# A change to a kernel

A Trainium2 kernel in raw Bass. Each change is traced through the code before it is run; then its result is given, and at the end why.

## The inputs

From the reference program:

~~~python
D_MODEL = 1024
BATCH = 1
SEQ = 512
DEPTH = 2
CHUNK = 64
N_MIXERS = 2
EPS = 1e-6
RET_HEADS = 4
RET_QK_DIM = D_MODEL // RET_HEADS
RET_V_DIM = 2 * D_MODEL // RET_HEADS
RET_QK_WIDTH = RET_HEADS * RET_QK_DIM
RET_WIDTH = RET_HEADS * RET_V_DIM
ROPE_BASE = 10000.0
ATT_HEADS = 16
ATT_HEAD_DIM = 2 * D_MODEL // ATT_HEADS
ATT_WIDTH = ATT_HEADS * ATT_HEAD_DIM
LEFT_CHUNKS = 8
BAND = (LEFT_CHUNKS + 1) * CHUNK
MAX_REL = 2 * CHUNK
N_RET_LAYERS = (DEPTH + 1) // 2
N_ATT_LAYERS = DEPTH // 2
DEPTH_2 = 1
D_MIX = 1024
GDN_HEADS = 4
GDN_HEAD_DIM = 128
GDN_WIDTH = 512
GDN_CONV = 4
GDN_CHUNK = 64
DSA_HEADS = 4
DSA_HEAD_DIM = 64
DSA_WIDTH = 256
DSA_Q_RANK = 256
DSA_KV_RANK = 128
IDX_HEADS = 4
IDX_DIM = 64
DSA_TOPK_MAX = 256
Q_BLOCK = 128
CONV_CH = 256
CONV_WIDTH = 31
MEM_LEN = 256
XA_HEADS = 4
XA_HEAD_DIM = 128
XA_WIDTH = 512
D_FF = 4 * D_MODEL
N_IN = 3 * GDN_WIDTH + GDN_WIDTH + 2 * GDN_HEADS + DSA_Q_RANK + DSA_KV_RANK + IDX_DIM + IDX_HEADS + 2 * CONV_CH
def setup_inputs(seed=0):
    out = dict(first_inputs(seed))
    for name, value in second_inputs(seed + 1).items():
        if name != "x":
            out[name + "_2"] = value
    return out
def setup_inputs(seed=0):
    import zlib
    import numpy as np
    out = dict(_drawn_inputs(seed))
    spreads = {}
    factors = {'att_q_g': 6.611,
     'att_k_g': 7.118,
     'norm_mix_2': 3.734,
     'gdn_norm_2': 8.0,
     'dsa_q_norm_2': 8.0,
     'dsa_k_norm_2': 8.0,
     'conv_dw_b_2': 6.028,
     'conv_ln_g_2': 28.724,
     'conv_ln_b_2': 22.474,
     'norm_mem_2': 8.0,
     'norm_cross_2': 8.0,
     'xa_q_norm_2': 8.0,
     'xa_k_norm_2': 8.0,
     'norm_mlp_2': 12.751}
    for name, (base, spread) in spreads.items():
        noise = np.random.default_rng([zlib.crc32(name.encode()), seed]).standard_normal(out[name].shape)
        drawn = base * np.exp(spread * noise) if base else spread * noise
        out[name] = __import__('jax').numpy.asarray(drawn.astype(out[name].dtype))
    for name, factor in factors.items():
        out[name] = (out[name] * factor).astype(out[name].dtype)
    return out
~~~

## The kernel

This version passes the check below. Parts that the changes do not touch are left out, as marked.

~~~python
from contextlib import ExitStack
import numpy as np
import concourse.bass as bass
from concourse import mybir
ALU = mybir.AluOpType
ACT = mybir.ActivationFunctionType
AX = mybir.AxisListType
F32 = mybir.dt.float32
F32R = mybir.dt.float32r
I32 = mybir.dt.int32
P = 128
D = 1024
S = 512
KT = D // P
NT = S // P
# ... lines 16 to 18 left out
RH, RQK, RV = 4, 256, 512
AH, AD = 16, 128
# ... lines 21 to 28 left out
RING = 4
# ... lines 30 to 68 left out
    def done(self, name=None):
        self.count += 1
        if name is not None:
            self.marks[name] = (self.count, self.loop)
        return self.sem, 1
# ... lines 74 to 80 left out
    def at(self, name, i=None):
        value, loop = self.known.get(name, (1, None))
        if loop is None:
            return self.sem, value
        per, start, first = self.known["loop " + loop]
        return self.sem, (i - first) * per + value
# ... lines 87 to 95 left out
def build(nc, ins, out, known):
    ctx = ExitStack()
    with ctx:
        def sb(name, shape, dt=F32, where=ctx):
            return where.enter_context(nc.sbuf_tensor(name, shape, dt))
        def sem(name):
            return ctx.enter_context(nc.semaphore(name))
# ... lines 103 to 115 left out
        hh = sb("hh", [P, KT, S], F32R)
        hl = sb("hl", [P, KT, S], F32R)
# ... lines 118 to 124 left out
        wh = sb("wh", [P, RING, KT, P], F32R)
        wl = sb("wl", [P, RING, KT, P], F32R)
# ... lines 127 to 133 left out
        acc = [ctx.enter_context(nc.psum_tensor(f"acc{b}", [P, S], F32)) for b in range(2)]
        sc = [ctx.enter_context(nc.psum_tensor(f"sc{b}", [P, S], F32)) for b in range(2)]
        ob = [ctx.enter_context(nc.psum_tensor(f"ob{b}", [P, S], F32)) for b in range(2)]
        st = ctx.enter_context(nc.psum_tensor("st", [P, S], F32))
        bc = ctx.enter_context(nc.psum_tensor("bc", [P, S], F32))
        raw_full = [sem(f"raw_full{s}") for s in range(RING)]
        high_done = sem("high_done")
        split_done = sem("split_done")
        unit_used = sem("unit_used")
# ... lines 143 to 151 left out
        PE = Steps(sem("tensor_steps"), known.get("PE", {}))
        AC = Steps(sem("scalar_steps"), known.get("AC", {}))
        V = Steps(sem("vector_steps"), known.get("V", {}))
        G = Steps(sem("gpsimd_steps"), known.get("G", {}))
        VG = Steps(sem("gate_sums"), known.get("VG", {}))
        PA = Steps(sem("ada_products"), known.get("PA", {}))
# ... lines 158 to 160 left out
        def at(name, shape, offset, dt=F32):
            size = 4
            for n in shape[1:]:
                size *= n
            assert offset + size <= REGION, (name, offset + size)
            return nc.alloc_sbuf_tensor_at(name, shape, dt, offset=region + offset)
        KB = 1024
        Yh = at("Yh", [P, 16, S], 0, F32R)
        Yl = at("Yl", [P, 16, S], 32 * KB, F32R)
        W = 64 * KB
        ada_w0 = [at(f"ada_w0{n}", [P, KT, S], n * 16 * KB) for n in range(4)]
        ADA_PART = [(1, 0), (0, 0), (1, 4), (0, 4)]
        ada_g0 = at("ada_g0", [P, KT, D], 0)
        x_tok = at("x_tok", [P, NT, D], W)
        ada_accg = at("ada_accg", [P, D], W + 39 * KB)
        ada_acc1 = at("ada_acc1", [P, 3 * D], W)
        ada_w1 = at("ada_w1", [P, 2, 3 * D], W + 12 * KB)
        q_ = at("ret_q", [P, 2, S], W)
        k_ = at("ret_k", [P, 2, S], W + 4 * KB)
# ... lines 180 to 185 stand in the diff
        sin_ = at("sin", [P, S], W + 37 * KB)
        ang = at("ang", [P, S], W + 24 * KB)
        pos = at("pos", [P, S], W + 26 * KB, I32)
        o_ = [q_[:, 0, :], q_[:, 1, :], k_[:, 0, :], k_[:, 1, :]]
        aq = at("att_q", [P, 2, S], W)
        ak = at("att_k", [P, 2, S], W + 4 * KB)
# ... lines 192 to 198 stand in the diff
        ph = at("mix_first_high", [P, KT, S], W, F32R)
        pl = at("mix_first_low", [P, KT, S], W + 16 * KB, F32R)
# ... lines 201 to 284 left out
        KOFF = [0, 512, 896, 1152]
        U = {}
# ... lines 287 to 293 left out
        def product(e, bank, u, c, rhs_high, rhs_low, start=True, stop=True, k1=KT, inputs=None, late=None, hook=None):
            s = c % RING
            e.wait_ge(split_done, u + 1)
            for k in range(k1):
                if inputs is not None:
                    e.wait_ge(*V.at(f"{inputs}h{k}"))
                if late is not None and late[0] == k:
                    e.wait_ge(*late[1])
# ... lines 302 to 305 left out
                if k == k1 - 1:
                    last.then_inc(unit_used, 1)
                if hook is not None:
                    hook(k)
        def feat(e, bank, u, c, inputs=None):
            product(e, bank, u, c, lambda k: hh[:, k, :], lambda k: hl[:, k, :], inputs=inputs)
        def pair(e, u, c, inputs=None, free=None, high=None, low=None, hooks={}):
# ... lines 313 to 316 left out
            for n, (b, k) in enumerate(order):
# ... lines 318 to 320 left out
                if k == 0:
                    e.wait_ge(split_done, u + b + 1)
# ... lines 323 to 329 left out
                if k == KT - 1:
                    last.then_inc(unit_used, 1)
        def tok(e, u, c, tag, free, lh=hh, ll=hl, tiles=NT, between=None, banks=acc):
            s = c % RING
            assert s % 2 == 0
            e.wait_ge(split_done, u + 2)
            for t in range(tiles):
                if t % 2 == 0:
                    e.wait_ge(*free[t // 2])
                o = banks[t // 2][:, (t % 2) * 256:(t % 2 + 1) * 256].rearrange("p (a n) -> p a n", a=2)
                for k in range(KT):
                    h, l = lh[:, k, t * P:(t + 1) * P], ll[:, k, t * P:(t + 1) * P]
                    e.matmul(o, h, wh[:, s:s + 2, k, :], start=(k == 0), stop=False)
                    e.matmul(o, h, wl[:, s:s + 2, k, :], start=False, stop=False)
                    last = e.matmul(o, l, wh[:, s:s + 2, k, :], start=False, stop=(k == KT - 1))
                if t == tiles - 1:
                    last.then_inc(unit_used, 2)
                elif t % 2 == 1:
                    last.then_inc(*PE.done(tag))
                if between is not None and t in between:
                    between[t]()
# ... lines 351 to 404 left out
        def norm_vector(e, tag, g, bias=None, xin=None, normed=None, hhi=None, hlo=None, n=S):
            xin, normed, hhi, hlo = (xT, hn, hh, hl) if xin is None else (xin, normed, hhi, hlo)
            e.wait_ge(*PE.at(f"{tag}bc"))
            def rest(k):
                e.wait_ge(*AC.at(f"{tag}hi{k}"))
                x, high = normed[:, k, :], hhi[:, k, :].bitcast(F32)
                if bias is None:
                    e.tensor_tensor(hlo[:, k, :], x, high, ALU.subtract).then_inc(*V.done(f"{tag}h{k}"))
                else:
                    e.scalar_tensor_tensor(out=hlo[:, k, :], in0=x, scalar=bias(k), in1=high,
                                           op0=ALU.add, op1=ALU.subtract).then_inc(*V.done(f"{tag}h{k}"))
# ... lines 416 to 431 left out
        def out_squares(e, tag, turns, tiles, before=None):
# ... lines 433 to 445 left out
        def flat_high(e, tag, name, j, g):
            e.wait_ge(*V.at(f"{name}x{j}"))
            e.activation(hh[:, j, :], xT[:, j, :], ACT.Copy, scale=sm(g, j, 1)).then_inc(*AC.done(f"{tag}hi{j}"))
        def flat_add(e, name, j):
            e.wait_ge(unit_used, U[name] + j + 1)
            bank = bc if name == "mix_out" and j == 0 else acc[j % 2]
            e.tensor_tensor(xT[:, j, :], bank[:, :], xT[:, j, :], ALU.add).then_inc(*V.done(f"{name}x{j}"))
        def flat_low(e, tag, j, g):
            e.wait_ge(*AC.at(f"{tag}hi{j}"))
            e.scalar_tensor_tensor(out=hl[:, j, :], in0=xT[:, j, :], scalar=sm(g, j, 1), in1=hh[:, j, :].bitcast(F32),
                                   op0=ALU.mult, op1=ALU.subtract).then_inc(*V.done(f"{tag}h{j}"))
        def out_tensor(e, tag, free, ready, gaps=None, between=None):
            c = U[tag]
            def turn(i):
                for half in range(2):
                    for b in range(2):
# ... lines 462 to 465 left out
                        product(e, ob[b], c + i * 4 + 2 * half + b, c + 2 * half + b,
                                lambda k: Yh[:, 8 * half + k, :], lambda k: Yl[:, 8 * half + k, :],
                                start=(half == 0), stop=(half == 1),
                                hook=None if between is None else lambda k: between(i, half, b, k))
# ... lines 470 to 478 left out
        def out_vector(e, tag, gate, between=None, sums=True):
# ... lines 480 to 482 left out
            with e.Fori(0, KT // 2) as i:
                V.enter(tag, i)
                for b in range(2):
                    x = xT[:, bass.ds(i * 2 + b, 1), :]
                    p = acc[b][:, :].unsqueeze(1)
                    e.wait_ge(unit_used, c + i * 4 + b + 3)
# ... lines 489 to 515 left out
        def _(e):
            def load(u, c, turn, src, k1=KT, n=P, col=0, k0=0):
                s = c % RING
                if c >= RING or not isinstance(turn, int):
                    e.wait_ge(split_done, u - RING + 1)
# ... lines 521 to 523 left out
            def load_ada0(n):
                part, k0 = ADA_PART[n]
                for j in range(KT // 2):
                    e.dma_start(ada_w0[n][:, 2 * j:2 * j + 2, :],
                                rows(ins["ada_w"][0], 2 * j, 2 * j + 2, part * D + k0 * P, S)).then_inc(ada_in[n][j], 16)
# ... lines 529 to 534 left out
            def load_ret(i, js):
                for j in js:
                    part, width, tile = columns_of[j]
# ... lines 538 to 591 left out
        def _(e):
            def split(s, turn, k1=KT):
                u = turn * RING + s
                e.wait_ge(raw_full[s], turn * 16 + 16)
                if not isinstance(turn, int):
                    e.wait_ge(unit_used, u - RING + 1)
                    e.sem_inc(slot_free, 1)
                e.tensor_scalar(wh[:, s, 0:k1, :], raw[:, s, 0:k1, :], 1.0, 1.0, ALU.mult, ALU.mult).then_inc(high_done, 1)
# ... lines 600 to 603 left out
                low.then_inc(split_done, 1)
# ... lines 605 to 612 left out
            def split_high(u):
                s = u % RING
                e.wait_ge(raw_full[s], u // RING * 16 + 16)
                e.wait_ge(unit_used, u - RING + 1)
                e.sem_inc(slot_free, 1)
                e.tensor_scalar(wh[:, s, :, :], raw[:, s, :, :], 1.0, 1.0, ALU.mult, ALU.mult).then_inc(high_done, 1)
            def split_low(u, half):
# ... lines 620 to 623 left out
                if half:
                    low.then_inc(split_done, 1)
# ... lines 626 to 652 left out
            e.wait_ge(unit_used, U["mix"] + len(MIX))
# ... lines 654 to 672 left out
        def _(e):
# ... lines 674 to 692 left out
            def ada_rows(n):
                e.wait_ge(*PA.at(f"rows{n}"))
                e.wait_ge(*(PA.at(f"cols{n - 2}") if n >= 2 else AC.at(f"n0ss{NT - 1}")))
                e.activation(sq[:, n % 2, :], sc[n % 2][:, :], ACT.Copy).then_inc(*AC.done(f"rows{n}"))
# ... lines 697 to 702 left out
            for k in range(KT):
# ... lines 704 to 708 left out
                e.activation(hh[:, k, :], hn[:, k, :], ACT.Identity, bias=mod[:, 0, 0, k:k + 1]).then_inc(*AC.done(f"n0hi{k}"))
            e.dma_start(dec[:, :], ins["decay"][0]).then_inc(decay_in, 16)
            e.dma_start(glev[:, :, :], ins["levels"].rearrange("p (l n) -> p l n", l=LEVELS)).then_inc(levels_in, 16)
            with e.Fori(0, RH) as i:
                AC.enter("ret_scalar", i)
                c = U["ret"] + i * 12
                e.wait_ge(*V.at("r_yl3", i - 1))
# ... lines 716 to 730 stand in the diff
                gate(0)
                gate(1)
                for n in range(4):
# ... lines 734 to 736 left out
                    e.activation((dg if n == 0 else sc[n % 2])[:, :], ob[n % 2][:, :], ACT.Square)\
# ... lines 738 to 745 left out
                e.wait_ge(*V.at("r_s3", i))
# ... lines 747 to 777 left out
            def att_evict(i, t, j):
                c = U["att"] + i * 8
                dst = (aq, ak)[j // 2][:, j % 2, :]
                e.wait_ge(unit_used, c + j + 1)
# ... lines 782 to 784 left out
                e.activation(dst, acc[j % 2][:, :], ACT.Copy,
                             scale=(qk_gain[:, 0:1] if j < 2 else 1.0)).then_inc(*AC.done(f"{t}qk{j}"))
# ... lines 787 to 794 stand in the diff
                    x = aS[:, h, QOFF[n]:QOFF[n] + (n + 1) * P]
                    r = h * 4 + n
# ... lines 797 to 802 left out
            def att_value(i, t, b):
                c = U["att"] + i * 8
# ... lines 805 to 812 stand in the diff
            e.wait_ge(*V.at("n1t0"))
            e.wait_ge(*V.at("mask"))
# ... lines 815 to 824 left out
            with e.Fori(1, AH // 2) as i:
                AC.enter("att_scalar", i, 1)
                att_evict(i, "a", 0)
                att_turned(i, "a", 0, (0, 1))
# ... lines 829 to 831 left out
                att_turned(i, "a", 0, (2, 3))
# ... lines 833 to 851 left out
            e.wait_ge(bias_in[0], 32 * (AH // 2 + 1))
            e.wait_ge(bias_in[1], 32 * (AH // 2))
# ... lines 854 to 861 left out
            def mix_high(k):
                e.wait_ge(*V.at(f"nmt{k}"))
                e.activation(hh[:, k, :], hn[:, k, :], ACT.Copy).then_inc(*AC.done(f"nmhi{k}"))
            def mix_evict(p):
                name, j = MIX[p]
                x = acc[p % 2]
                e.wait_ge(*(V.at(f"nms{p}") if p < 2 else (unit_used, U["mix"] + p + 1)))
# ... lines 869 to 1026 left out
            def dsa_probs(g, h, part):
                if g:
                    e.wait_ge(*PE.at("d_o0"))
                e.wait_ge(*PE.at(f"d_pt{g}{h}{part}"))
                a = 0
                for n in range(*TURNED[part]):
                    w_ = (NT - n) * P
                    e.activation(dP[:, h, KOFF[n]:KOFF[n] + w_], bc[:, a:a + w_], ACT.Copy)\
                     .then_inc(*AC.done(f"d_ptc{g}{h}{part}"))
# ... lines 1036 to 1074 left out
            for t in range(NT):
                e.wait_ge(*PE.at(f"g_vn{t}"))
                e.activation(gvn[:, t % 2, :, :], heads(sc[t % 2]), ACT.Copy).then_inc(*AC.done(f"g_vnc{t}"))
# ... lines 1078 to 1112 left out
            for h in range(XH):
                e.wait_ge(unit_used, U["xa_k"] + 1 + h)
# ... lines 1115 to 1117 left out
            def cross_values(j):
                e.wait_ge(unit_used, U["xa_v"] + 2 + 2 * j)
# ... lines 1120 to 1123 left out
            def cross_query(h):
                e.wait_ge(unit_used, U["xa_q"] + 1 + h)
# ... lines 1126 to 1165 left out
            for half in range(2):
                if half:
                    e.wait_ge(*PE.at("nfbc"))
                    e.activation(fscale[:, :], bc[:, :], ACT.Copy).then_inc(*AC.done("nfscale"))
                    e.wait_ge(unit_used, U["mlp_out0"] + 16)
                with e.Fori(0, 4) as i:
                    AC.enter(f"mlp{half}_scalar", i)
                    for j in range(4):
                        b = j % 2
                        e.wait_ge(unit_used, U[f"mlp_in{half}"] + j + 1 + i * 4)
# ... lines 1176 to 1186 left out
        def _(e):
# ... lines 1188 to 1210 left out
            def ada_turned(n):
                part, k0 = ADA_PART[n]
# ... lines 1213 to 1220 left out
            def first_unit(j, k0, k1):
                u = U["ret"] + j
                bank = (acc[0], acc[1], ob[0], ob[1])[j]
                e.wait_ge(split_done, u + 1)
                for k in range(k0, k1):
                    e.wait_ge(*V.at(f"n0h{k}"))
                    e.matmul(bank[:, :], wh[:, u % RING, k, :], hh[:, k, :], start=(k == 0), stop=False)
                    e.matmul(bank[:, :], wh[:, u % RING, k, :], hl[:, k, :], start=False, stop=False)
                    last = e.matmul(bank[:, :], wl[:, u % RING, k, :], hh[:, k, :], start=False, stop=(k == KT - 1))
                if k1 == KT:
                    last.then_inc(unit_used, 1)
# ... lines 1232 to 1244 left out
            ada_turned(3)
            first_unit(2, 0, 4)
# ... lines 1247 to 1252 stand in the diff
                    pair(e, c, U["ret"], None, [V.at(f"r_g{j + 2}", i - 1) for j in range(2)])
# ... lines 1254 to 1261 stand in the diff
                        e.wait_ge(*V.at(f"r_s{n - 2}", i))
                    for d in range(2):
                        last = e.matmul(sc[n % 2][:, 0:(NT - n) * P], k_[:, d, n * P:(n + 1) * P],
# ... lines 1265 to 1279 stand in the diff
                e.wait_ge(*V.at("r_ss3", i))
                turned_squares(e, dg, st, "r_cols3")
                e.wait_ge(*V.at("r_g1", i))
                feat(e, acc[1], c + 11, U["ret"] + 11)
# ... lines 1284 to 1319 left out
            for n in range(16, 24):
                last = e.matmul(sc[0][:, n:n + 1], ada_acc1[:, n * P:(n + 1) * P], ones[:, 0:1], start=True, stop=True)
            last.then_inc(*PE.done("ada1gate"))
            norm_spread(e, "n1")
            def att_scores(i, t, h, n):
# ... lines 1325 to 1331 left out
                e.matmul(sc[n % 2][:, 0:(n + 1) * P], aq[:, h, n * P:(n + 1) * P], ak[:, h, 0:(n + 1) * P],
                         start=True, stop=True).then_inc(*PE.done(f"{t}sc{h}{n}"))
            def att_turned(i, t, h, n):
                r = h * NT + n
# ... lines 1336 to 1344 stand in the diff
                last.then_inc(*PE.done(f"{t}pt{h}{n}"))
# ... lines 1346 to 1354 stand in the diff
                if n >= 2:
                    e.wait_ge(*V.at(f"{t}sum{n - 2}", i))
                turned_squares(e, sq[:, n % 2, :], (st, bc)[n % 2], f"{t}cols{n}")
            def att_qk(i, t, free, inputs=None):
# ... lines 1359 to 1367 left out
                for j in range(4):
# ... lines 1369 to 1372 left out
                    if t == "a":
# ... lines 1374 to 1381 left out
                        if j == 2:
                            att_values(i, t, 0)
                            att_turned(i, t, 1, 0)
                            att_turned(i, t, 1, 1)
                        if j == 3:
                            att_turned(i, t, 1, 2)
                            att_turned(i, t, 1, 3)
            def att_vg(i, t):
# ... lines 1390 to 1392 left out
                def values_and_spread():
                    if t == "a":
                        att_values(i, t, 1)
                    e.wait_ge(*V.at(f"{t}root", i))
                    spread(e, f"{t}bc0", c0=8)
                tok(e, c + 4, U["att"] + 4, f"{t}v", [AC.at(f"{t}qk2", i), AC.at(f"{t}qk3", i)],
                    between={0: last_sums, 1: values_and_spread})
                e.wait_ge(*V.at(f"{t}k0", i))
# ... lines 1401 to 1411 stand in the diff
            att_qk(0, "p", lambda j: V.at(f"ret_outx{KT - 1}"), "n1")
            att_vg(0, "p")
            with e.Fori(1, AH // 2) as i:
# ... lines 1415 to 1417 left out
                PE.leave(AH // 2 - 1)
            def last_scores():
                att_scores(AH // 2, "z", 1, 2)
# ... lines 1421 to 1433 stand in the diff
                    for b in range(2):
                        if half == 0:
                            e.wait_ge(*(V.at(f"att_outx{n + b - 2}") if n else V.at(f"ag{b}", AH // 2 - 1)))
                        if n == 0 and b == 0:
                            e.wait_ge(*ready[half])
# ... lines 1439 to 1447 stand in the diff
                e.wait_ge(*AC.at(f"att_outsq{KT - 1}"))
                columns(e, sq[:, 1, :], 0, False, "last", f"nmcols{KT - 1}")
# ... lines 1450 to 1563 left out
            for p in range(len(MIX)):
# ... lines 1565 to 1570 left out
                if p >= 4:
# ... lines 1572 to 1576 left out
                    product(e, acc[p % 2], u, u, lambda k: hh[:, k, :], lambda k: hl[:, k, :],
                            hook=second_index if p == 11 else None)
# ... lines 1579 to 1624 left out
            def dsa_scores(g, h, part):
                r0 = h * DD
                i = g * 2 + h
                if part:
                    e.wait_ge(*V.at(f"d_s{i}{part - 1}"))
# ... lines 1630 to 1636 left out
                last.then_inc(*PE.done(f"d_sc{i}{part}"))
            def dsa_transposes(g, h, part):
                e.wait_ge(*V.at(f"d_norm{g}{h}"))
                if part or h:
                    e.wait_ge(*AC.at(f"d_ptc{g}{h}{part - 1}" if part else f"d_ptc{g}02"))
# ... lines 1642 to 1648 left out
                last.then_inc(*PE.done(f"d_pt{g}{h}{part}"))
# ... lines 1650 to 1751 left out
            def mix_out_part(j, ks):
                u = U["mix_out"] + j
                for k in ks:
                    if k == 4:
                        e.wait_ge(split_done, u + 1)
# ... lines 1757 to 1762 left out
                    if k == 3:
                        last.then_inc(unit_used, 1)
# ... lines 1765 to 1815 left out
            def out_flat(name, ready, k1, between=None, late=None):
                e.wait_ge(*ready)
                for j in range(KT):
                    if name == "mix_out" and j < 3:
                        mix_out_part(j, range(4))
                    else:
                        bank = acc[j % 2] if name != "mix_out" else mix_bank[j]
                        if j >= 2:
                            e.wait_ge(*V.at(f"{name}x{j - 2}"))
                        product(e, bank, U[name] + j, U[name] + j, lambda k: Mh[:, k, :], lambda k: Ml[:, k, :], k1=k1,
                                late=late if j == 0 else None)
# ... lines 1827 to 1833 left out
            for h in range(XH):
                u = U["xa_k"] + h
                e.wait_ge(*AC.at(f"m{KT - 2 + h}" if h < 2 else f"x_k{h - 2}"))
                e.wait_ge(split_done, u + 1)
# ... lines 1838 to 1844 left out
                last.then_inc(unit_used, 1)
# ... lines 1846 to 1944 left out
        def _(e):
# ... lines 1946 to 1979 left out
            def ada_mod(n):
                part, k0 = ADA_PART[n]
# ... lines 1982 to 2014 left out
            with e.Fori(0, RH) as i:
                V.enter("ret_vector", i)
                c = U["ret"] + i * 12
                for a, x in ((0, q_), (2, k_)):
                    e.wait_ge(*AC.at(f"r_qk{a + 1}", i))
# ... lines 2020 to 2022 left out
                    step(e, e.tensor_tensor(t2, x2, sin_[:, :], ALU.mult), V)
                    e.tensor_tensor(x1, x1, cos_[:, :], ALU.mult).then_inc(*V.done())
# ... lines 2025 to 2035 stand in the diff
                                           op0=ALU.add, op1=ALU.mult).then_inc(*V.done(f"r_g{n}"))
                gate(0)
                gate(1)
                for n in range(1, 4):
                    e.wait_ge(*AC.at(f"r_sq{n}", i))
                    step(e, e.tensor_tensor(dg[:, :], dg[:, :], sc[n % 2][:, :], ALU.add), V, f"r_ss{n}")
                e.wait_ge(*PE.at("r_cols3", i))
                step(e, e.tensor_reduce(rs[:, 1, 0:NT], st[:, :].rearrange("p (t n) -> p t n", t=NT), AX.X, ALU.add), V)
                step(e, e.tensor_scalar(rs[:, 1, 0:NT], rs[:, 1, 0:NT], 1.0 / RV, EPS, ALU.mult, ALU.add), V)
# ... lines 2045 to 2048 left out
                def rest(n):
                    e.wait_ge(*AC.at(f"r_yh{n}", i))
                    e.tensor_tensor(Yl[:, bass.ds(i * 4 + n, 1), :], o_[n].unsqueeze(1),
                                    Yh[:, bass.ds(i * 4 + n, 1), :].bitcast(F32), ALU.subtract)\
# ... lines 2053 to 2072 left out
            def ret_out_add(n):
                e.wait_ge(unit_used, U["ret_out"] + n // 2 * 4 + n % 2 + 3)
# ... lines 2075 to 2110 left out
            def att_scores(i, t, h, n):
                x = aS[:, h, QOFF[n]:QOFF[n] + (n + 1) * P]
                r = h * 4 + n
                e.wait_ge(*PE.at(f"{t}sc{h}{n}", i))
# ... lines 2115 to 2129 left out
            def att_out_value(i, t, h):
                e.wait_ge(*PE.at(f"{t}o{h}", i))
                e.scalar_tensor_tensor(out=ay[:, h, :], in0=sc[h][:, :], scalar=0.5, in1=ag[:, h, :],
                                       op0=ALU.mult, op1=ALU.mult).then_inc(*V.done(f"{t}y{h}"))
            def att_low(pair, i, t, h):
                e.wait_ge(*AC.at(f"{t}yh{h}", i))
# ... lines 2136 to 2145 stand in the diff
                e.tensor_reduce(rs[:, 1, 4 * n:4 * n + 4], (st, bc)[n % 2][:, :].rearrange("p (t n) -> p t n", t=NT),
                                AX.X, ALU.add).then_inc(*V.done(f"{t}sum{n}"))
            def att_roots(i, t):
                e.wait_ge(*V.last())
                step(e, e.tensor_scalar(rs[:, 1, 0:16], rs[:, 1, 0:16], 1.0 / AD, EPS, ALU.mult, ALU.add), V)
                roots(e, 0, 16, f"{t}root")
                step(e, e.tensor_scalar(rs[:, 0, 0:8], rs[:, 0, 0:8], AD ** -0.5, None, ALU.mult), V)
# ... lines 2153 to 2158 left out
                                       op0=ALU.add, op1=ALU.mult).then_inc(*V.done(f"{t}g{h}"))
            def att_second(i, t):
# ... lines 2161 to 2166 stand in the diff
                att_normalize(i, t, 0)
                att_gate(i, t, 1)
# ... lines 2169 to 2175 left out
            att_second(0, "p")
            with e.Fori(1, AH // 2) as i:
# ... lines 2178 to 2187 stand in the diff
                att_key(i, "a", 0)
                att_low(i - 1, i, "a", 1)
# ... lines 2190 to 2198 stand in the diff
                                       op0=ALU.mult, op1=ALU.add).then_inc(*V.done(f"att_outx{n}"))
            def att_out_sum(n):
# ... lines 2201 to 2206 left out
            def first_low(n):
                e.wait_ge(*AC.at(f"nphi{n}"))
                e.scalar_tensor_tensor(out=pl[:, n, :], in0=xT[:, n, :], scalar=sm("norm_mix", n, 1),
                                       in1=ph[:, n, :].bitcast(F32), op0=ALU.mult, op1=ALU.subtract).then_inc(*V.done(f"nph{n}"))
# ... lines 2211 to 2221 left out
            def mix_low(k):
                e.wait_ge(*AC.at(f"nmhi{k}"))
                e.tensor_tensor(hl[:, k, :], hn[:, k, :], hh[:, k, :].bitcast(F32), ALU.subtract).then_inc(*V.done(f"nmh{k}"))
            def mix_scaled(p):
                e.wait_ge(*V.at("nmscale"))
                e.wait_ge(unit_used, U["mix"] + p + 1)
# ... lines 2228 to 2251 left out
            def conv_tap(j, k):
                w_ = small[:, cw + j * CONVW + CONVW - 1 - k:cw + j * CONVW + CONVW - k]
                if k == 0:
                    e.wait_ge(*V.at(f"c_in{j}"))
                    e.tensor_scalar(co[:, j, :], sc[j][:, :], w_, None, ALU.mult).then_inc(*V.done(f"c_{k}{j}"))
# ... lines 2257 to 2321 left out
            def bank(x):
# ... lines 2323 to 2339 left out
            def centre():
                e.wait_ge(*PE.at("c_mbc"))
                for j in range(2):
                    e.tensor_tensor(co[:, j, :], co[:, j, :], bc[:, :], ALU.subtract).then_inc(*V.done(f"c_centered{j}"))
# ... lines 2344 to 2427 left out
            e.wait_ge(unit_used, U["mix"] + len(MIX))
            for t in (2, 3, 0, 1):
                gdn_rows(t, "g_kq", sc + ob, gQKT, "g_QKT")
            def dsa_scores(g, h, part):
                i = g * 2 + h
                e.wait_ge(*PE.at(f"d_sc{i}{part}"))
                if g:
                    e.wait_ge(*PE.at(f"d_pt0{h}{(1, 2, 2)[part]}"))
                a = 0
                for n in range(*SCORES[part]):
# ... lines 2438 to 2441 left out
                    e.scalar_tensor_tensor(out=x, in0=st[:, a:a + w_], scalar=dsc[:, col:col + 1], in1=m,
                                           op0=ALU.mult, op1=ALU.add).then_inc(*V.done(f"d_s{i}{part}"))
# ... lines 2444 to 2517 left out
            def scaled(t):
                e.wait_ge(*PE.at(f"g_obc{t}"))
                e.scalar_tensor_tensor(out=goz[:, t, :, :], in0=goz[:, t, :, :], scalar=gc[:, 14, 0:1],
                                       in1=bank(sc[t % 2]), op0=ALU.mult, op1=ALU.mult).then_inc(*V.done(f"g_y{t}"))
            def low(t):
                e.wait_ge(*AC.at(f"g_hi{t}"))
                e.tensor_tensor(Ml[:, 0:GH, t * P:(t + 1) * P], goz[:, t, :, :],
                                Mh[:, 0:GH, t * P:(t + 1) * P].bitcast(F32), ALU.subtract).then_inc(*V.done(f"g_lo{t}"))
            for t in range(NT - 1):
                e.wait_ge(*PE.at(f"g_U{t}"))
                if t == 0:
                    e.tensor_copy(gst[0][:, :, :], bank(acc[0])).then_inc(*V.done("g_S0"))
# ... lines 2530 to 2739 left out
~~~

## The check

Each version is built for the chip and then run in the instruction-level simulator with its race detector on. The run must end, and the outputs must be finite and agree with the reference within bounds. A version can fail by a data race, a semaphore race, a deadlock, NaN or inf, wrong values, a read of memory that it has not written, or a refusal by the build. The simulator fills memory that was never written with NaN and refuses most reads of bytes that still belong to an earlier tile.

## Change 1, to the kernel above

~~~diff
--- before.py
+++ after.py
@@ -180,6 +180,10 @@
         v_ = at("ret_v", [P, NT, RV], W + 8 * KB)
         s_ = at("ret_gate", [P, 4, S], W + 16 * KB)
         t_ = at("ret_scores", [P, 10 * P], W + 24 * KB)
+        vh_ = at("ret_v_high", [P, NT - 1, RV], W + 8 * KB, F32R)
+        vl_ = at("ret_v_low", [P, NT - 1, RV], 24 * KB, F32R)
+        th_ = at("ret_scores_high", [P, 9 * P], 56 * KB, F32R)
+        tl_ = at("ret_scores_low", [P, 9 * P], W + 24 * KB, F32R)
         tmp = at("ret_tmp", [P, 2, S], W + 29 * KB)
         dec = at("ret_decay", [P, S], W + 33 * KB)
         cos_ = at("cos", [P, S], W + 35 * KB)
@@ -192,7 +196,11 @@
         av = at("att_v", [P, NT, 2 * AD], W + 8 * KB)
         ag = at("att_gate", [P, 2, S], W + 12 * KB)
         aS = at("att_scores", [P, 2, 10 * P], W + 16 * KB)
-        aP = at("att_probs_t", [P, 2, 10 * P], W + 26 * KB)
+        avh = at("att_v_high", [P, NT - 1, 2 * AD], W + 8 * KB, F32R)
+        avl = Yl[:, 14:16, :].rearrange("p h (t n) -> p h t n", t=NT)
+        aP = at("att_probs_t", [P, 10 * P], W + 26 * KB)
+        aPh = at("att_probs_high", [P, 9 * P], W + 26 * KB, F32R)
+        aPl = at("att_probs_low", [P, 9 * P], W + 31 * KB, F32R)
         ab = at("att_bias", [P, 2, S], W + 36 * KB)
         ay = at("att_y", [P, 2, S], W + 40 * KB)
         amax = sb("amax", [P, 3, 16])
@@ -716,15 +724,17 @@
                 for j, dst in enumerate((q_[:, 0, :], q_[:, 1, :], k_[:, 0, :], k_[:, 1, :])):
                     e.wait_ge(unit_used, c + j + 1)
                     e.activation(dst, (acc + ob)[j][:, :], ACT.Copy).then_inc(*AC.done(f"r_qk{j}"))
-                for n in range(2):
-                    for b in range(2):
-                        if b == 0:
-                            e.wait_ge(*PE.at(f"r_v{n}", i))
-                        else:
-                            e.wait_ge(unit_used, c + 6 + 2 * n)
-                        e.activation(v_[:, 2 * b:2 * b + 2, n * 256:(n + 1) * 256],
-                                     acc[b][:, :].rearrange("p (t n) -> p t n", t=2), ACT.Copy)\
-                         .then_inc(*AC.done(f"r_v{n}{b}"))
+                for t in (2, 3, 0, 1):
+                    if t % 2 == 0:
+                        e.wait_ge(*PE.at(f"r_v{t}", i))
+                    else:
+                        e.wait_ge(unit_used, c + 6 if t == 3 else c + 8)
+                    e.activation((v_ if t == 3 else vh_)[:, t, :], (acc + ob)[t][:, :], ACT.Copy)\
+                     .then_inc(*AC.done(f"r_v{t}"))
+                for n in range(3):
+                    part = slice(KOFF[n], KOFF[n] + (NT - n) * P)
+                    e.wait_ge(*V.at(f"r_s{n}", i))
+                    e.activation(th_[:, part], t_[:, part], ACT.Copy).then_inc(*AC.done(f"r_th_{n}"))
                 def gate(n):
                     e.wait_ge(unit_used, c + 9 + n)
                     e.activation(s_[:, n, :], acc[n % 2][:, :], ACT.Tanh, scale=0.5).then_inc(*AC.done(f"r_th{n}"))
@@ -787,8 +797,8 @@
             def att_turned(i, t, h, ns):
                 for n in ns:
                     e.wait_ge(*PE.at(f"{t}pt{h}{n}", i))
-                    e.activation(aP[:, h, KOFF[n]:KOFF[n] + (NT - n) * P], ob[n % 2][:, 0:(NT - n) * P],
-                                 ACT.Copy).then_inc(*AC.done(f"{t}pt{h}{n}"))
+                    e.activation((aP if n == NT - 1 else aPh)[:, KOFF[n]:KOFF[n] + (NT - n) * P],
+                                 ob[n % 2][:, 0:(NT - n) * P], ACT.Copy).then_inc(*AC.done(f"{t}pt{h}{n}"))
             def att_exp(i, t, h):
                 e.wait_ge(*V.at(f"{t}nm{h}", i))
                 for n in range(NT):
@@ -805,8 +815,12 @@
                 e.wait_ge(*(PE.at(f"{t}v", i) if b == 0 else (unit_used, c + 6)))
                 if t == "a" and b == 0:
                     e.wait_ge(*PE.at("ao1", i))
-                e.activation(av[:, 2 * b:2 * b + 2, :], acc[b][:, :].rearrange("p (t n) -> p t n", t=2),
-                             ACT.Copy).then_inc(*AC.done(f"{t}v{b}"))
+                if b == 0:
+                    e.activation(avh[:, 0:2, :], acc[0][:, :].rearrange("p (t n) -> p t n", t=2),
+                                 ACT.Copy).then_inc(*AC.done(f"{t}v0"))
+                else:
+                    e.activation(avh[:, 2, :], acc[1][:, 0:256], ACT.Copy).then_inc(*AC.done(f"{t}v2"))
+                    e.activation(av[:, 3, :], acc[1][:, 256:512], ACT.Copy).then_inc(*AC.done(f"{t}v1"))
             def att_gate(i, t, h):
                 e.wait_ge(unit_used, U["att"] + i * 8 + 7 + h)
                 e.activation(ag[:, h, :], acc[h][:, :], ACT.Tanh, scale=0.5).then_inc(*AC.done(f"{t}th{h}"))
@@ -1247,6 +1261,27 @@
             for j in range(3):
                 first_unit(j, 4, KT)
             first_unit(3, 0, KT)
+            def ret_values(i, u, c):
+                s0 = c % RING
+                def tile(t, bank, a, n):
+                    for k in range(KT):
+                        s, o = s0 + a, bank[:, a * P:(a + n) * P].rearrange("p (a n) -> p a n", a=n)
+                        h, l = hh[:, k, t * P:(t + 1) * P], hl[:, k, t * P:(t + 1) * P]
+                        e.matmul(o, h, wh[:, s:s + n, k, :], start=(k == 0), stop=False)
+                        e.matmul(o, h, wl[:, s:s + n, k, :], start=False, stop=False)
+                        last = e.matmul(o, l, wh[:, s:s + n, k, :], start=False, stop=(k == KT - 1))
+                    return last
+                e.wait_ge(split_done, u + 2)
+                for t in range(2):
+                    e.wait_ge(*AC.at(f"r_qk{t}", i))
+                    tile(t, acc[t], 0, 2)
+                e.wait_ge(split_done, u + 4)
+                e.wait_ge(*AC.at("r_qk2", i))
+                tile(2, ob[0], 0, 4).then_inc(*PE.done("r_v2"))
+                e.wait_ge(*AC.at("r_qk3", i))
+                tile(3, ob[1], 0, 4).then_inc(unit_used, 2)
+                tile(0, acc[0], 2, 2).then_inc(*PE.done("r_v0"))
+                tile(1, acc[1], 2, 2).then_inc(unit_used, 2)
             def ret_head(i):
                 c = U["ret"] + i * 12
                 if not isinstance(i, int):
@@ -1254,8 +1289,7 @@
                     for j in range(2, 4):
                         e.wait_ge(*AC.at(f"r_oc{j}", i - 1))
                         feat(e, ob[j % 2], c + j, U["ret"] + j)
-                tok(e, c + 4, U["ret"] + 4, "r_v0", [AC.at("r_qk0", i), AC.at("r_qk1", i)])
-                tok(e, c + 6, U["ret"] + 6, "r_v1", [AC.at("r_v00", i), AC.at("r_v01", i)])
+                ret_values(i, c + 4, U["ret"] + 4)
                 e.wait_ge(*V.at("r_rope3", i))
                 for n in range(NT):
                     if n >= 2:
@@ -1265,15 +1299,19 @@
                                         q_[:, d, n * P:S], start=(d == 0), stop=(d == 1))
                     last.then_inc(*PE.done(f"r_sc{n}"))
                 for n in range(2):
-                    e.wait_ge(*AC.at(f"r_v1{n}", i))
+                    e.wait_ge(*V.at(f"r_vl{n}", i))
                     feat(e, acc[n], c + 8 + n, U["ret"] + 8 + n)
-                e.wait_ge(*V.at("r_s3", i))
+                e.wait_ge(*V.at("r_tl2", i))
                 for n in range(4):
                     if n >= 2:
                         e.wait_ge(*AC.at(f"r_oc{n - 2}", i))
-                    for t in range(NT):
-                        last = e.matmul(ob[n % 2][:, t * P:S], v_[:, t, n * P:(n + 1) * P],
-                                        t_[:, KOFF[t]:KOFF[t] + (NT - t) * P], start=(t == 0), stop=(t == NT - 1))
+                    for t in range(NT - 1):
+                        o, part = ob[n % 2][:, t * P:S], slice(KOFF[t], KOFF[t] + (NT - t) * P)
+                        e.matmul(o, vh_[:, t, n * P:(n + 1) * P], th_[:, part], start=(t == 0), stop=False)
+                        e.matmul(o, vh_[:, t, n * P:(n + 1) * P], tl_[:, part], start=False, stop=False)
+                        e.matmul(o, vl_[:, t, n * P:(n + 1) * P], th_[:, part], start=False, stop=False)
+                    last = e.matmul(ob[n % 2][:, (NT - 1) * P:S], v_[:, NT - 1, n * P:(n + 1) * P],
+                                    t_[:, KOFF[NT - 1]:KOFF[NT - 1] + P], start=False, stop=True)
                     last.then_inc(*PE.done(f"r_o{n}"))
                 e.wait_ge(*V.at("r_g0", i))
                 feat(e, acc[0], c + 10, U["ret"] + 10)
@@ -1336,9 +1374,9 @@
                 if n == 0:
                     e.wait_ge(*(V.at(f"{t}norm1", i) if h else V.at("anorm0", i - 1)))
                 if r >= 2:
-                    e.wait_ge(*AC.at(f"{t}pt{(r - 2) // NT}{(r - 2) % NT}", i))
+                    e.wait_ge(*(AC.at(f"{t}pt03", i) if r == 5 else V.at(f"{t}pl{(r - 2) // NT}{(r - 2) % NT}", i)))
                 else:
-                    e.wait_ge(*AC.at(f"apt1{n + 2}", i - 1))
+                    e.wait_ge(*(AC.at("apt13", i - 1) if n else V.at("apl12", i - 1)))
                 for m in range(n, NT):
                     last = e.transpose(ob[n % 2][:, (m - n) * P:(m - n + 1) * P],
                                        aS[:, h, QOFF[m] + n * P:QOFF[m] + (n + 1) * P], ident)
@@ -1346,9 +1384,14 @@
             def att_values(i, t, h):
                 e.wait_ge(*V.at(f"{t}s1{h + 2}", i))
                 e.wait_ge(*AC.at(f"{t}pt{h}3", i))
-                for n in range(NT):
-                    last = e.matmul(sc[h][:, n * P:S], av[:, n, h * P:(h + 1) * P],
-                                    aP[:, h, KOFF[n]:KOFF[n] + (NT - n) * P], start=(n == 0), stop=(n == NT - 1))
+                e.wait_ge(*V.at(f"{t}pl{h}2", i))
+                for n in range(NT - 1):
+                    o, part = sc[h][:, n * P:S], slice(KOFF[n], KOFF[n] + (NT - n) * P)
+                    e.matmul(o, avh[:, n, h * P:(h + 1) * P], aPh[:, part], start=(n == 0), stop=False)
+                    e.matmul(o, avh[:, n, h * P:(h + 1) * P], aPl[:, part], start=False, stop=False)
+                    e.matmul(o, avl[:, h, n, :], aPh[:, part], start=False, stop=False)
+                last = e.matmul(sc[h][:, (NT - 1) * P:S], av[:, NT - 1, h * P:(h + 1) * P],
+                                aP[:, KOFF[NT - 1]:KOFF[NT - 1] + P], start=False, stop=True)
                 last.then_inc(*PE.done(f"{t}o{h}"))
             def att_squares(i, t, n):
                 e.wait_ge(*AC.at(f"{t}sq{n}", i))
@@ -1401,11 +1444,12 @@
                 spread(e, f"{t}bc1", c0=12)
                 att_scores(i, t, 0, 0)
                 att_scores(i, t, 0, 1)
-                e.wait_ge(*AC.at(f"{t}v0", i))
+                e.wait_ge(*V.at(f"{t}vl0", i))
                 feat(e, acc[0], c + 6, U["att"] + 6)
                 att_scores(i, t, 0, 2)
                 att_scores(i, t, 0, 3)
                 e.wait_ge(*AC.at(f"{t}v1", i))
+                e.wait_ge(*V.at(f"{t}vl1", i))
                 feat(e, acc[1], c + 7, U["att"] + 7)
                 att_scores(i, t, 1, 0)
                 att_scores(i, t, 1, 1)
@@ -1421,13 +1465,20 @@
                 att_scores(AH // 2, "z", 1, 3)
                 att_turned(AH // 2, "z", 0, 0)
                 att_turned(AH // 2, "z", 0, 1)
-            def last_values():
-                att_turned(AH // 2, "z", 0, 2)
-                att_turned(AH // 2, "z", 0, 3)
-                att_values(AH // 2, "z", 0)
-                for n in range(NT):
-                    att_turned(AH // 2, "z", 1, n)
-                att_values(AH // 2, "z", 1)
+            def last_turned(k):
+                if k == 1:
+                    att_turned(AH // 2, "z", 0, 2)
+                    att_turned(AH // 2, "z", 0, 3)
+                if k == 4:
+                    att_values(AH // 2, "z", 0)
+                    att_turned(AH // 2, "z", 1, 0)
+                    att_turned(AH // 2, "z", 1, 1)
+                if k == 7:
+                    att_turned(AH // 2, "z", 1, 2)
+                    att_turned(AH // 2, "z", 1, 3)
+            def last_values(k):
+                if k == 1:
+                    att_values(AH // 2, "z", 1)
             ready = [V.at("ayl1", AH // 4), V.at("ayl1", AH // 4 + 2)]
             for n in range(0, KT, 2):
                 for half in range(2):
@@ -1439,9 +1490,10 @@
                         u = U["att_out"] + 2 * n + 2 * half + b
                         product(e, acc[b], u, u, lambda k: Yh[:, 8 * half + k, :], lambda k: Yl[:, 8 * half + k, :],
                                 start=(half == 0), stop=(half == 1),
-                                late=(6, V.at("zyl1")) if n == 0 and half == 1 and b == 0 else None)
-                        if n == 0 and half == 0:
-                            (last_scores, last_values)[b]()
+                                late=(6, V.at("zyl1")) if n == 0 and half == 1 and b == 0 else None,
+                                hook={(0, 1): last_turned, (1, 0): last_values}.get((half, b)) if n == 0 else None)
+                        if n == 0 and half == 0 and b == 0:
+                            last_scores()
             def mix_squares():
                 e.wait_ge(*V.at(f"att_outss{KT - 2}"))
                 columns(e, dg, 0, "first", False)
@@ -2025,11 +2077,20 @@
                     step(e, e.tensor_tensor(x2, x2, cos_[:, :], ALU.mult), V)
                     e.tensor_tensor(x1, x1, t2, ALU.subtract).then_inc(*V.done(f"r_rope{a}"))
                     step(e, e.tensor_tensor(x2, x2, t1, ALU.add), V, f"r_rope{a + 1}")
+                for t in (2, 0, 1):
+                    e.wait_ge(*AC.at(f"r_v{t}", i))
+                    e.tensor_tensor(vl_[:, t, :], (acc + ob)[t][:, :], vh_[:, t, :].bitcast(F32), ALU.subtract)\
+                     .then_inc(*V.done(f"r_vl{t}"))
                 e.wait_ge(decay_in, i * 16 + 16)
                 for n in range(NT):
                     e.wait_ge(*PE.at(f"r_sc{n}", i))
                     e.tensor_tensor(t_[:, KOFF[n]:KOFF[n] + (NT - n) * P], sc[n % 2][:, 0:(NT - n) * P],
                                     dec[:, 0:(NT - n) * P], ALU.mult).then_inc(*V.done(f"r_s{n}"))
+                for n in range(3):
+                    part = slice(KOFF[n], KOFF[n] + (NT - n) * P)
+                    e.wait_ge(*AC.at(f"r_th_{n}", i))
+                    e.tensor_tensor(tl_[:, part], t_[:, part], th_[:, part].bitcast(F32), ALU.subtract)\
+                     .then_inc(*V.done(f"r_tl{n}"))
                 def gate(n):
                     e.wait_ge(*AC.at(f"r_th{n}", i))
                     e.scalar_tensor_tensor(out=s_[:, n, :], in0=s_[:, n, :], scalar=1.0, in1=acc[n % 2][:, :],
@@ -2136,10 +2197,24 @@
                 e.tensor_tensor(Yl[:, bass.ds(pair * 2 + h, 1), :], ay[:, h, :].unsqueeze(1),
                                 Yh[:, bass.ds(pair * 2 + h, 1), :].bitcast(F32), ALU.subtract)\
                  .then_inc(*V.done(f"{t}yl{h}"))
+            def att_probs_low(i, t, h, n):
+                part = slice(KOFF[n], KOFF[n] + (NT - n) * P)
+                e.wait_ge(*AC.at(f"{t}pt{h}{n}", i))
+                e.tensor_tensor(aPl[:, part], ob[n % 2][:, 0:(NT - n) * P], aPh[:, part].bitcast(F32), ALU.subtract)\
+                 .then_inc(*V.done(f"{t}pl{h}{n}"))
+            def att_value_low(i, t, b):
+                tiles = slice(2 * b, 2 + b)
+                e.wait_ge(*AC.at(f"{t}v{2 * b}", i))
+                e.tensor_tensor(avl[:, :, tiles, :].rearrange("p h t n -> p t h n"),
+                                acc[b][:, 0:(512, 256)[b]].rearrange("p (t h n) -> p t h n", h=2, n=AD),
+                                avh[:, tiles, :].bitcast(F32).rearrange("p t (h n) -> p t h n", h=2), ALU.subtract)\
+                 .then_inc(*V.done(f"{t}vl{b}"))
             def att_first(i, t):
                 for n in (2, 3):
                     att_scores(i, t, 1, n)
                 att_maxima(t, 1)
+                att_probs_low(i, t, 0, 0)
+                att_probs_low(i, t, 0, 1)
                 att_normalize(i, t, 1)
             def att_sum(i, t, n):
                 e.wait_ge(*PE.at(f"{t}cols{n}", i))
@@ -2161,6 +2236,8 @@
                 att_key(i, t, 1)
                 e.wait_ge(bias_in[0], i * 32 + 32)
                 for n in range(NT):
+                    if n % 2 == 0:
+                        att_value_low(i, t, n // 2)
                     att_scores(i, t, 0, n)
                 att_maxima(t, 0)
                 att_gate(i, t, 0)
@@ -2178,10 +2255,14 @@
                 V.enter("att_vector", i, 1)
                 att_first(i, "a")
                 att_sum(i, "a", 0)
+                att_probs_low(i, "a", 0, 2)
                 att_sum(i, "a", 1)
                 att_out_value(i, "a", 0)
+                att_probs_low(i, "a", 1, 0)
+                att_probs_low(i, "a", 1, 1)
+                att_low(i - 1, i, "a", 0)
                 att_sum(i, "a", 2)
-                att_low(i - 1, i, "a", 0)
+                att_probs_low(i, "a", 1, 2)
                 att_sum(i, "a", 3)
                 att_roots(i, "a")
                 att_out_value(i, "a", 1)
@@ -2190,9 +2271,14 @@
                 att_second(i, "a")
                 V.leave(AH // 2 - 1)
             att_first(0, "z")
-            for h in range(2):
-                att_out_value(0, "z", h)
-                att_low(AH // 2 - 1, 0, "z", h)
+            att_probs_low(0, "z", 0, 2)
+            att_out_value(0, "z", 0)
+            att_probs_low(0, "z", 1, 0)
+            att_probs_low(0, "z", 1, 1)
+            att_low(AH // 2 - 1, 0, "z", 0)
+            att_probs_low(0, "z", 1, 2)
+            att_out_value(0, "z", 1)
+            att_low(AH // 2 - 1, 0, "z", 1)
             def att_out_add(n):
                 e.wait_ge(unit_used, U["att_out"] + n // 2 * 4 + n % 2 + 3)
                 e.scalar_tensor_tensor(out=xT[:, n, :], in0=acc[n % 2][:, :], scalar=mod[:, 1, 2, n:n + 1], in1=xT[:, n, :],
~~~

### Trace

1. Hunks in order.
- Retention aliases: `vh_` at W+8K (over `v_` tiles 0–2), `vl_` at 24K, `th_` at 56K, `tl_` at W+24K (over `t_`).
- Attention aliases: `avh` over `av`, `avl = Yl[:, 14:16]`, single-head `aP`, `aPh` at W+26K, `aPl` at W+31K.
- ACT retention: V evicted per token tile from `(acc+ob)[t]`; `th_` copies, marks `r_th_{n}`.
- ACT `att_turned` writes `aPh`/`aP`; `att_value` writes `avh`/`av`, new mark `v2`.
- PE `ret_values` replaces two `tok` calls; new waits `r_vl`, `r_tl2`; three-term output matmuls.
- PE `att_turned`, `att_values`, `att_vg`: new waits `pl`, `vl`.
- PE tail: `last_turned`, `last_values` become hooks inside `product`.
- V: `vl_`, `tl_`, `aPl`, `avl` producers and their call sites.

2. Addresses. `vl_` is 3·512·4 = 6144 B at 24K–30K, which is `Yh[:, 12:15]` (2 KiB per slot). `th_` is 9·128·4 = 4608 B at 56K–60.5K, which is `Yl[:, 12:14]` and the first part of slot 14. Head i writes Y slots 4i..4i+3, so only head 3 meets them. Its `rest(n)` waits `r_yh{n}`; the `Yh` writes lie in left-out lines, after ACT's squares for n=3. `tl_` ends at W+28.5K, and `t_` tile 3 starts at column 1152, byte 4608, so it survives. `aPh` covers W+26K–30.5K, `aP` tile 3 W+30.5K–31K, `aPl` W+31K–35.5K, below `ab` at W+36K. No space grows.

3. `ret_values`, PSUM groups. For head 0, u = U["ret"]+4. `s0 = c % RING`; four slots need s0 = 0. The old `tok` asserted only evenness, and `U["ret"]` is left out. The order is `tile(0, acc[0], 0, 2)`, `tile(1, acc[1], 0, 2)`, `ob[0]`, `ob[1]` at full width, then `tile(0, acc[0], 2, 2)` with `start=(k == 0)`. Does that second start spoil columns 0:256? The Trainium skill, "PSUM — Partial Sum Buffer", states that a first matmul clears the bits of the bank, not the data. The first group ended at k=7 and nothing adds to it afterwards, so the data stays. The moving operand for n=4 is 4·128 = 512 columns, one bank.

4. `unit_used`. `tile(3)` increments by 2 after the last reader of slots 0,1, giving c+6; `tile(1, acc[1], 2, 2)` gives c+8. ACT waits `r_v2` for t=2, c+6 for t=3, `r_v0` for t=0 and c+8 for t=1; each follows a complete bank. The banks are free through `AC.at("r_qk{t}")` for all four. `split_done >= u+4` needs unit c+7 split, which needs `unit_used >= c+4`, met by the four qk units. The totals per head stay at 12.

5. Retention readers of the banks. V `vl_[:, t]` waits `r_v{t}` and reads the same bank after ACT. PE overwrites `acc[n]` only after `V.at("r_vl{n}")`. The removed waits `AC r_v10/r_v11` covered all of `v_`. Now `ob[0]` is rewritten after `r_tl2`, counted after `r_vl2` on V. `ob[1]` and `v_[:, 3]`: `r_vl0` waited `AC r_v0`, which ACT counts after `r_v3`. That closes it.

6. Scores split. ACT `th_` waits `r_s{n}`; V `tl_` waits `r_th_{n}` and rewrites `t_` in place. `r_tl2` is counted after `r_s3`, so tile 3 is ready as well. Deadlock? V: rope, `r_vl` (needs ACT `r_v1`, needs only PE `ret_values`), `r_s`, `r_tl`, gates. PE: values, `r_rope3`, scores, `r_vl`, feat, `r_tl2`. For n≥2 the scores wait `r_s{n-2}`, which follows `r_vl1`, available by then. ACT: `r_v`, `r_th_`, `gate(0)`. No cycle. The names `r_th_0` and `r_th0` differ.

7. Names over shared bytes. `vh_`, `vl_`, `th_`, `tl_`, `aPh`, `aPl`, `avh` are each written under their own name before being read; `v_[:, 3]`, `aP[:, 1152:]`, `av[:, 3]` likewise. The next head's `t_` write follows `r_sc`, after the earlier PE reads. In the output group t=0 covers columns 0:512 with start, and the last matmul is fp32 on fp32 into the same group, as each operand pair shares one dtype.

8. Single-head `aP`: can ACT write head 1's probabilities while PE still reads head 0's? ACT waits `PE pt1n`. At j==2 PE issues `att_values(i,t,0)` and then `att_turned(i,t,1,0)`. A transpose is a matmul, and the Trainium skill, "TensorE: Matmul & The Clock Gate", states that matmuls complete in program order. V's `aPl` write waits the ACT mark. The next trip's head 0 transposes follow `att_values(...,1)` in `att_vg`. The tail keeps this order: values(z,0) at k=4 before turned(z,1,0); values(z,1) later.

9. Reuse of `ob` by transposes. r=2 waits `pl00`, r=3 `pl01`, r=4 `pl02`, r=5 `AC pt03` (tile 3 has no low part), r=6 `pl10`, r=7 `pl11`. Next trip r=0 waits `apl12`, r=1 `apt13`. Each is the last reader of that bank parity.

10. Attention cycle check, trip i. V `att_first` does scores 12, 13, maxima, then `pl00`, `pl01`, then `norm1`. `pl00` needs ACT `att_turned(i,"a",0,(0,1))`, which follows `att_evict(0)` and needs PE turned(0,0), gated by the previous trip only. ACT exp of head 1 needs `nm1`, given before `pl00`. PE r=4 needs `norm1` and `pl02`; `pl02` follows `sum0`, which needs `cols0`. Then `sum1`, `y0`, `pl10`, `pl11`, which PE needs at j==3. The exact place of `att_squares` in PE is left out; `cols0` and `cols1` belong to earlier evictions, and the old order already had `att_out_value(0)` after `sum1`. `sum2` precedes `pl12`, needed by values(1) in `between[1]`, after `last_sums` in `between[0]`. No cycle appears in the printed lines.

11. `avl`. It is written in `att_second` after `AC v0`/`v2`. In trip i, ACT `v0` waits `PE ao1`, so the earlier reads have ended. `att_values` has no direct `vl` wait, but PE waits `vl0`, `vl1` in the preceding `att_vg`. `feat` into `acc[1]` waits both `v1` and `vl1`. Could V read `acc[1]` (after `v2`) while ACT still reads `acc[1][:, 256:512]` for `v1`? V waits only `AC v2`; ACT's next instruction reads the same bank. The Trainium skill, "PSUM — Partial Sum Buffer", counts read against read by two engines on one bank and quadrant as a collision. V reaches `att_value_low(1)` after scores 00 and 01, which need PE work after `k0`, but no printed wait on `v1` lies between. PE's waits before scores 00, 01 are `V k0` and left-out lines; `vl0` covers only `v0`. `att_key` is left out. On the printed lines the pair ACT-read `acc[1][:, 256:512]` and V-read `acc[1][:, 0:256]` is unordered.

12. Slots 14, 15 of `Yl`. `att_low(7,0,"z",0)` writes slot 14 after `zyh0`, behind `zo0`; values(z,1) reads only `avl[:, 1]`, slot 15, written after `zo1`. The product reads slots 14, 15 from k=6 behind `zyl1`; the hook at k=1 issues values(z,1) earlier. The hooks use `sc` and `ob`, not the open `acc` groups.

13. Weighing. Counts, aliases and accumulation groups close. The one open item is step 11: two reads of `acc[1]`, disjoint columns, no write, with no printed edge from `v1` to V's read. The separate mark `v2` releases V one instruction early. It is a possible bank conflict, not a certain one, since two score tiles precede V's read, and whether the detector flags read against read the Trainium skill does not say. The riskiest ordered access is the shared `aPh`, closed by `att_values(i,t,0)` preceding `att_turned(i,t,1,0)`. The forecast is a pass, with the bank conflict as the main alternative.

Verdict before the run: it passes the check (chance of passing: 57 in 100).

### Result

The version failed with a data race.

~~~text
PsumBankConflict: PSUM bank conflict (core 0): DVE READ(acc1) and the earlier Activation READ(acc1) both use PSUM bank 1, partitions 0-31, and nothing orders them: the earlier instruction is Activation instruction #183 and engine DVE is only synchronized with Activation instructions through #182.
Prior Instruction I-1819 : ACT Activation out=[dt.float32@att_v_83_set+768:[[1024, 128], [1, 256]]] in=[dt.float32@acc1_set+256:[[512, 128], [1, 256]], 0, 1, 0] func=ActivationFunctionType.Copy  update:S[scalar_steps]++1
Current Instruction I-9813 : DVE TensorTensor wait:S[scalar_steps]>=289 out=[dt.float32r@Yl_56_set+7424:[[8192, 128], [512, 2], [1, 128]]] in=[dt.float32@acc1_set:[[512, 128], [1, 256]], dt.float32@att_v_high_86_set+512:[[768, 128], [1, 256]]] op=AluOpType.subtract  update:S[vector_steps]++1
~~~

## Trying a fix

Step 11 found this: Activation #183 is the `v1` copy of `acc[1][:, 256:512]`, and DVE, released by `v2` at `scalar_steps` >= 289, is ordered only through #182. A repair needs a wait for `v1`, counted after `v2`; the reader `att_value_low` is where it belongs.

~~~diff
--- before.py
+++ after.py
@@ -2205,5 +2205,5 @@
             def att_value_low(i, t, b):
                 tiles = slice(2 * b, 2 + b)
-                e.wait_ge(*AC.at(f"{t}v{2 * b}", i))
+                e.wait_ge(*AC.at(f"{t}v{b}", i))
                 e.tensor_tensor(avl[:, :, tiles, :].rearrange("p h t n -> p t h n"),
                                 acc[b][:, 0:(512, 256)[b]].rearrange("p (t h n) -> p t h n", h=2, n=AD),
~~~

With b = 1 the wait now names `v1`, the later copy, which also covers `v2`; b = 0 still waits `v0`. No count changes. ACT issues `v1` directly after `v2` with no wait between, so no cycle arises. The retention and `ob` low parts already follow the only ACT reader of their bank contents. The remaining risk is a second fault in the attention loop or its tail, beyond where this run stopped, or values. Chance of passing: 82 in 100.

The patched version passed the check.

The run confirms that waiting for `v1` in `att_value_low` orders the two reads of `acc[1]`, and that no further fault shows in the check; the patched version was not run on a chip. The patch cures the fault. It gives up only the overlap of VectorE's read with ACT's second copy, which was the fault itself, and keeps the whole split. The mark `v2` now has no waiter in the printed lines.

## Why change 1 failed

The rule that decides the case stands on the page cited in step 11: two engines on one PSUM bank and quadrant at once collide, read against read and disjoint columns included. Before the change `acc[1]` had one ACT eviction in `att_value`, and VectorE did not read the values there. On a chip, an overlap would raise the collision error and give wrong reads, by the same page; how often the two overlap is not run.

The trace in hindsight. Step 11 found the fault exactly: "the pair ACT-read `acc[1][:, 256:512]` and V-read `acc[1][:, 0:256]` is unordered", and it cited the collision rule. Step 13 then discounted it: "a possible bank conflict, not a certain one, since two score tiles precede V's read". That assumed elapsed work could stand in for an ordering edge. The message faults the two reads because "nothing orders them", so timing is no defence. The printed lines of `att_vg` give the two score tiles no edge from `v1`, and the message confirms that the left-out lines add none: `att_scores(i, t, 0, 0)` and `(0, 1)` are issued before PE's `e.wait_ge(*AC.at(f"{t}v1", i))`. Step 13 also doubted whether read against read would be flagged, although step 11 had just established it as a real collision. It named the unordered pair as its one open item and still forecast a pass; an access that no line closed should have decided the verdict.

To carry over. When one engine's eviction of a PSUM bank is split into several instructions and another engine gains a read of that bank, check that the new read is ordered, directly or through other waits, against each of those instructions that touches the same quadrant of the bank, even for reads of disjoint columns. Two engines' accesses to one bank and quadrant with no ordering path between them are a fault however much work lies between.
